# A change to a kernel

A Trainium2 kernel in Tile. Each change is traced through the code before it is run; then its result is given, and at the end why.

## The inputs

From the reference program:

~~~python
D_MODEL = 1024
BATCH = 1
SEQ = 256
DEPTH = 2
N_MIXERS = 2
N_POOL_GROUPS = 4
POOL_GROUP = D_MODEL // N_POOL_GROUPS
POOL_WINDOWS = (2, 4, 8, 16)
N_HEADS = 16
QK_NOPE = 64
QK_ROPE = 32
V_HEAD = 64
Q_LORA = D_MODEL // 4
KV_LORA = D_MODEL // 8
ROPE_THETA = 10000.0
D_FF = 11 * D_MODEL // 4
Q_BLOCK = 128
EPS = 1e-6
N_MOD = 9
N_POOL_LAYERS = (DEPTH + 1) // 2
N_MLA_LAYERS = DEPTH // 2
ATTN_SCALE = (QK_NOPE + QK_ROPE) ** -0.5
DEPTH_2 = 1
N_HEADS_A = 8
N_KV_HEADS_A = 2
HEAD_DIM_A = 64
IDX_HEADS = 8
IDX_DIM = 64
TOPK_MAX = 256
CONV_CH = 512
CONV_WIDTH = 31
N_MEM = 256
MEM_HEADS = 4
MEM_HEAD_DIM = 128
N_BRANCHES = 3
N_GROUPS = 4
EXPERTS_PER_GROUP = 8
N_EXPERTS = N_GROUPS * EXPERTS_PER_GROUP
TOP_K_INNER = 2
D_FF_EXPERT = 256
IN_COLS = sum(SPLIT_SIZES)
_drawn_inputs = setup_inputs
def setup_inputs(seed=0):
    out = dict(first_inputs(seed))
    for name, value in second_inputs(seed + 1).items():
        if name != "x":
            out[name + "_2"] = value
    return out
def setup_inputs(seed=0):
    import zlib
    import numpy as np
    out = dict(_drawn_inputs(seed))
    spreads = {}
    factors = {'pool_b': 2.883,
     'mla_q_norm': 4.269,
     'g_mix_2': 3.305,
     'b_gate_2': 8.0,
     'g_qa_2': 8.0,
     'g_ka_2': 8.0,
     'g_idx_k_2': 5.437,
     'conv_b_2': 8.0,
     'ln_g_2': 15.05,
     'ln_b_2': 37.712,
     'g_mem_2': 8.0,
     'g_qm_2': 8.0,
     'g_km_2': 8.0,
     'b_rg_2': 64.0,
     'b_re_2': 58.167,
     'g_ffn_2': 7.681}
    for name, (base, spread) in spreads.items():
        noise = np.random.default_rng([zlib.crc32(name.encode()), seed]).standard_normal(out[name].shape)
        drawn = base * np.exp(spread * noise) if base else spread * noise
        out[name] = __import__('jax').numpy.asarray(drawn.astype(out[name].dtype))
    for name, factor in factors.items():
        out[name] = (out[name] * factor).astype(out[name].dtype)
    return out
~~~

## The kernel

This version passes the check below. Parts that the changes do not touch are left out, as marked.

~~~python
from contextlib import ExitStack, contextmanager
import numpy as np
import concourse.bacc as bacc
import concourse.bass as bass
import concourse.tile as tile
from concourse import mybir
from concourse.bass_utils import run_bass_kernel_spmd
F32 = mybir.dt.float32
F32R = mybir.dt.float32r
AF = mybir.ActivationFunctionType
OP = mybir.AluOpType
AX = mybir.AxisListType
PSUM = bass.MemoryType.PSUM
S = 256
D = 1024
KT = D // 128
# ... lines 17 to 24 left out
GATE = 6
FILL = 4, 5, 6
WHOLE = 18
LINEAR = (0, 1), (2, 3), (4,), (5,), (6,), (7,), ()
SHARE = 2
SINGLE = 1000
# ... lines 31 to 33 left out
SCORES = 3, 5
ORDERS = "q q f s q d p q s d b", "q q f q d a q a d b"
WARM = 2, 2, 4, 2, 8
MAN = {mybir.EngineType.PE, mybir.EngineType.SP}
UNIT = 1024
BLK = 3 * UNIT
def late_units(l, s):
    out = [(c, l, s, j) for j in range(4) for c in "gu"] + [("o", l, s, 0)]
    for j in range(4, NJ):
        out += [("o", l, s, j - 3), ("g", l, s, j), ("u", l, s, j)]
    return out + [("o", l, s, NJ - i) for i in (3, 2, 1)]
# ... lines 45 to 51 stand in the diff
    return [units[i:i + 3] for i in range(0, len(units), 3)]
def spread(main, extra, first, last):
    out, k = list(main[:first]), 0
    for i in range(first, len(main)):
        want = min(len(extra), (i - first + 1) * len(extra) // (last - first))
        out += extra[k:want] + [main[i]]
        k = want
    return out
def mla_units():
    u = [("li", q) for q in range(4)] + [("ur", 0), ("un", 0), ("un", 1), ("uk", 0), ("uk", 1)]
    return u + [("uv", 0), ("uv", 1)] + [("mo", k) for k in range(8)]
def memory_units():
    return [("mem", 0), ("mem", 1)] + [("mk", q) for q in range(4)] + [("mv", q) for q in range(4)]
def mix_units():
    u = [("kv", q) for q in range(3)] + [(n, q) for n in ("qi", "qm", "qa") for q in range(4)]
    u += [("cv", i) for i in (0, 4, 1, 5, 2, 6, 3, 7)]
    u += [("br", 2, k) for k in range(4)] + [("gt", 16 + k) for k in range(8)]
    u += [("gt", k) for k in range(8)] + [("br", 0, k) for k in range(4)]
    u += [("gt", 8 + k) for k in range(8)] + [("br", 1, k) for k in range(4)]
    return u + [("wo", k) for k in range(8)]
def moe_blocks():
    out = [[("rt", 0)]]
    for e in range(N_EXP):
        out.append([("eu", e, q) for q in range(3)])
        out.append([("eu", e, 3)] + ([("ed", e - 2, 0), ("ed", e - 2, 1)] if e > 1 else []))
    return out + [[("ed", N_EXP - i, 0), ("ed", N_EXP - i, 1)] for i in (2, 1)]
def first_steps():
    return [(w[0], int(w[1:] or 0)) for w in FIRST.split()]
def first_unit(step, k):
    return {"s": [("ada", 0, KT + k)], "h": [("ada", 0, k)], "p": [("adp", 0, k)]}.get(step, [])
def plan():
    main, u = late_units(0, 0), []
    for step, k in first_steps():
        u += main[2 * k:2 * k + 2] if step == "c" else first_unit(step, k)
    u += spread(main[8:], ada_units(0, 16, 64), *SPREAD)
    u += [("pw", 0), ("pw", 1), ("pm", 0), ("pm", 1)]
# ... lines 88 to 93 left out
def packed(w, per):
# ... lines 95 to 97 left out
    for q in range(0, k, per):
# ... lines 99 to 101 left out
        out.append(u)
# ... lines 103 to 105 left out
def pool_window():
# ... lines 107 to 109 left out
    for g, w in enumerate(WINDOWS):
        lo, hi = np.clip(t - w // 2, 0, S), np.clip(t + w // 2, 0, S)
        cnt[g] = hi - lo
        m[:, g] = (t[:, None] >= lo) & (t[:, None] < hi)
# ... lines 114 to 116 left out
def unit_array(u, a):
# ... lines 118 to 126 left out
    if k == "adp":
# ... lines 128 to 133 left out
    if k == "pw":
        w = a["pool_w"][0][2 * u[1]:2 * u[1] + 2]
        return w.reshape(2, 2, 128, 256).transpose(2, 0, 1, 3).reshape(128, UNIT)
    if k == "pm":
# ... lines 138 to 140 left out
    if k in ("ur", "un"):
        w = a["mla_w_uq"][0]
        if k == "ur":
# ... lines 144 to 157 left out
    if k in ("kv", "qi", "qa", "qm", "cv", "gt"):
# ... lines 159 to 167 left out
        o = (1352 if k == "cv" else 2888) + u[1] * 128
# ... lines 169 to 176 left out
    if k == "rt":
# ... lines 178 to 197 left out
def col_array(a):
    out = []
    for name, w in COLS:
        out.append(np.reshape(a[name], (w, 128)).T)
    i = [n for n, _ in COLS].index("conv_w_2")
# ... lines 203 to 245 left out
class Feed:
    def __init__(self, b, stream, blocks, raw_bufs, unit_bufs):
        self.b, self.nc, self.stream, self.blocks = b, b.nc, stream, blocks
        self.R, self.U = raw_bufs, unit_bufs
        self.raw = [b.keep.tile([128, BLK], F32, name=f"raw{i}") for i in range(self.R)]
        self.hi, self.lo = (list(a) for a in zip(*(self.places(s) for s in range(self.U))))
# ... lines 252 to 258 left out
        for _ in range(min(self.R, len(blocks))):
            self.load()
    def load(self):
        i = self.loaded
        if i < len(self.blocks):
            n = len(self.blocks[i]) * UNIT
            step = UNIT if i < SINGLE else n
# ... lines 266 to 272 left out
    def src(self, k):
        i, q, _ = self.units[k]
        assert i < self.loaded
        return self.raw[i % self.R][:, q * UNIT:(q + 1) * UNIT]
    def can(self):
# ... lines 278 to 280 left out
        i, _, u = self.units[k]
# ... lines 282 to 310 left out
        for _ in range(n):
# ... lines 312 to 335 left out
    def more(self, pool, n):
        for s in range(self.U, self.U + n):
            for c, a in (("hi", self.hi), ("lo", self.lo)):
                a.append(pool.tile([128, UNIT], F32R, name=f"w{c}{s}"))
# ... lines 340 to 343 left out
    def whole(self, u):
        k = self.until(u)
        return self.src(k), lambda: self.finish(k)
    def as_float(self, u):
        s = self.slot_of[self.place[u]]
        a = [self.b.keep.tile([128, UNIT], F32, name=f"wf{c}", tag=f"w{c}{s}") for c in ("hi", "lo")]
        self.hi[s] = self.lo[s] = None
        return a
    def release(self, u):
        s = self.slot_of[self.place[u]]
        if self.hi[s] is None:
            self.hi[s], self.lo[s] = self.places(s)
        self.open.append(s)
    def places(self, s):
        return [self.b.keep.tile([128, UNIT], F32R, name=f"w{c}{s}", tag=f"w{c}{s}") for c in ("hi", "lo")]
    def held(self, u):
        s = self.slot_of[self.place[u]]
        return self.hi[s], self.lo[s]
COMMON = ("sqa", "sq", "sqh", "z", "ry", "gc", "shc", "scc", "rc", "rce")
class Build:
    def __init__(self, tc, ins, keep, psum):
        self.tc, self.nc, self.ins, self.keep = tc, tc.nc, ins, keep
        banks = [psum.tile([128, 512], F32, name=f"bank{i}") for i in range(8)]
        self.F, self.Y = banks[:4], banks[4:]
# ... lines 368 to 379 left out
        self.gate = []
# ... lines 381 to 391 left out
    def silu_c(self):
# ... lines 393 to 395 left out
        for k in range(KT):
            nc.tensor.matmul(self.Y[2 + k // 4][:, (k % 4) * 128:(k % 4 + 1) * 128], c[:, k:k + 1].to_broadcast([128, 128]),
                             self.const("ident"), start=k % 4 == 0, stop=True, skip_group_check=True)
        return lambda: [nc.scalar.copy(self.sc[:, i * 512:(i + 1) * 512], self.Y[2 + i]) for i in range(2)]
# ... lines 400 to 407 left out
    def streams(self, pool):
        self.stream = lambda name, dtype: pool.tile([128, KT, 258], dtype, name=name, tag=name)
        self.hh, self.hl = self.stream("hh", F32R), self.stream("hl", F32R)
        self.r = pool.tile([128, S], F32, name="r")
        for h in (self.hh, self.hl):
# ... lines 413 to 425 left out
    def behind(self):
        with ExitStack() as st:
            for i in self.gate:
# ... lines 429 to 436 left out
    def t(self, name, shape, dtype=F32, bufs=2, tag=None):
        if name in self.rings:
            self.rings[name].append(self.rings[name].pop(0))
            return self.rings[name][-1]
        pool = self.base if name in COMMON else self.tmp
        kw = {} if tag is None else {"tag": tag}
        return pool.tile([128] + list(shape), dtype, name=name, bufs=bufs, **kw)
    def ada_unit(self, u, raw):
        _, l, t = u
        self.nc.vector.scalar_tensor_tensor(raw, raw, 1.0, self.sc, op0=OP.mult, op1=OP.mult,
                                            accum_out=self.mod[l][:, t:t + 1])
    def mods(self, l, s, which, k=0, n=KT):
        o = s * 24 + which * 8 + k
        self.feed.until(("ada", l, o + n - 1))
        return self.mod[l][:, o:o + n], self.col("ada_b", l * 72 + o, n)
    def pre_cols(self, l, s, k=0, n=KT, into=None):
        nc = self.nc
        sh, sca = into or (self.t("shc", [KT]), self.t("scc", [KT]))
        a, b = sh[:, k:k + n], sca[:, k:k + n]
        m, bb = self.mods(l, s, 1, k, n)
        nc.vector.tensor_add(b, m, bb)
        nc.vector.scalar_tensor_tensor(b, b, 1.0, self.col("norm_g", (l * 6 + 2 * s) * 8 + k, n),
                                       op0=OP.add, op1=OP.mult)
        m, bb = self.mods(l, s, 0, k, n)
        nc.vector.tensor_add(a, m, bb)
        return sh, sca
    def post_cols(self, l, s, weight):
# ... lines 464 to 467 left out
        nc.vector.tensor_scalar(g, g, 1.0, weight, op0=OP.add, op1=OP.mult)
        nc.vector.tensor_mul(g, g, self.col("norm_g", (l * 6 + 2 * s + 1) * 8, 8))
        return g
    def rsqrt(self, v, n, name="rq"):
        nc = self.nc
        e, r = self.t(name + "e", [n]), self.t(name, [n])
        self.summed = nc.vector.tensor_scalar(e, v, EPS, None, op0=OP.add)
        nc.gpsimd.tensor_tensor(r, e, self.const("mhalf")[:, :n], op=OP.pow)
        return r
    def rstd_cols(self, parts, bank, const):
        nc, o = self.nc, self.const(const)
        for i, p in enumerate(parts):
            for b in range(2):
                nc.tensor.matmul(bank[:, b * 128:(b + 1) * 128], p[:, b * 128:(b + 1) * 128], o,
                                 start=b == 0 and i == 0, stop=i == len(parts) - 1, skip_group_check=True)
        return self.rsqrt(bank[:, 0:256:128], 2, "rc")
    def spread_cols(self, rc, bank, out=None):
        nc = self.nc
        for t in range(2):
            nc.tensor.matmul(bank[:, t * 128:(t + 1) * 128], rc[:, t:t + 1].to_broadcast([128, 128]),
                             self.const("ident"), start=t == 0, stop=True, skip_group_check=True)
        if out is not None:
# ... lines 490 to 508 left out
    def mm3(self, out, w, x, start, stop):
        nc = self.nc
        for i, (a, b) in enumerate(((w[0], x[0]), (w[1], x[0]), (w[0], x[1]))):
            nc.tensor.matmul(out, a, b, start=start and i == 0, stop=stop and i == 2,
                             skip_group_check=True)
    def split(self, hi, lo, src):
        self.nc.scalar.copy(hi, src)
        return self.nc.vector.tensor_sub(lo, src, hi.bitcast(F32))
    def split_scaled(self, hi, lo, src, scale):
        a = self.nc.scalar.activation(hi, src, AF.Copy, scale=scale)
        return a, self.nc.vector.scalar_tensor_tensor(lo, src, scale, hi.bitcast(F32), op0=OP.mult, op1=OP.subtract)
    def pair(self, name, shape, src, bufs=2):
        hi, lo = self.t(name + "h", shape, F32R, bufs), self.t(name + "l", shape, F32R, bufs)
        self.split(hi, lo, src)
        return hi, lo
    def h_at(self, k, c=slice(0, S)):
# ... lines 525 to 533 stand in the diff
        with self.tc.issue_after(after.ins):
            self.nc.scalar.activation(self.t("func", [1]), self.col("norm_g"), func)
# ... lines 536 to 542 stand in the diff
        both = self.tc.manual_schedule(engines={mybir.EngineType.DVE, mybir.EngineType.Activation})
        if rc is None:
# ... lines 545 to 574 stand in the diff
            self.gate = []
        fill[1]()
    def ffn(self, l, s, pre=None):
        nc, f, F, Y = self.nc, self.feed, self.F, self.Y
        w, act = {}, {}
        def bank(j):
            return F[j % 4]
        def pairs(j):
            return (F[2 * j:2 * j + 2] if j < 2 else Y[2 * (j % 2):2 * (j % 2) + 2])
        def take(j):
            for c in "gu":
                w[c, j] = f.take((c, l, s, j))
        def part(j, i, k):
            c = slice(k * 128, (k + 1) * 128)
            wt = w["gu"[i], j]
            if pre:
                out, x, start = pairs(j)[i][:, :258], self.h_at(k, slice(0, 258)), k == 0
            else:
                out, x, start = bank(j)[:, i * S:(i + 1) * S], self.h_at(k), k == 0 and i == 0
            self.mm3(out, (wt[0][:, c], wt[1][:, c]), x, start, k == KT - 1)
        def evac(j):
            sg, av = self.t("sg", [S]), self.t("av", [S])
            if pre:
                sw, gu = self.t("sw", [2]), self.t("gu", [2, S])
                for i in range(2):
                    ps = pairs(j)[i]
                    nc.scalar.copy(sw[:, i:i + 1], ps[:, S:S + 1])
                    nc.vector.tensor_mul(gu[:, i], ps[:, :S], self.r)
                nc.scalar.activation(sg, gu[:, 0], AF.Silu, bias=sw[:, 0:1])
                nc.vector.scalar_tensor_tensor(av, gu[:, 1], sw[:, 1:2], sg, op0=OP.add, op1=OP.mult)
# ... lines 605 to 607 left out
            act[j] = self.pair("a", [S], av, 3)
        def gemm2(j):
            wt = f.take(("o", l, s, j))
            a = act.pop(j)
            for d in range(KT):
                c = slice(d * 128, (d + 1) * 128)
                self.mm3(self.yt(d), (wt[0][:, c], wt[1][:, c]), a, j == 0 and d % 2 == 0, j == NJ - 1)
            f.free()
        if pre:
            for j in range(2):
                take(j)
            for k in range(KT):
                for j in range(2):
                    for i in range(2):
                        part(j, i, k)
# ... lines 623 to 625 left out
            rc = self.rstd_cols(parts, Y[2], "o1024")
            for i in range(2):
                for k in range(KT):
                    part(2, i, k)
                if i == 0:
                    self.spread_cols(rc, Y[3], self.r)
            f.free(2)
            take(3)
            for i in range(2):
                for k in range(KT):
                    part(3, i, k)
            f.free(2)
            self.gate = [self.summed]
            self.Y, self.F = F, Y
        else:
            self.first_chunks(take, part)
# ... lines 642 to 644 left out
        for j in range(4, NJ):
# ... lines 646 to 648 left out
            for k in range(KT):
                for i in range(2):
                    part(j, i, k)
# ... lines 652 to 658 left out
    def shift_column(self, k):
        w, done = self.feed.whole(("adp", 0, k))
        out = self.Y[2][:, k:k + 1]
        for i in range(KT):
            self.nc.tensor.matmul(out, w[:, i * 128:(i + 1) * 128], self.cc[:, i:i + 1], start=i == 0, stop=i == KT - 1,
                                  skip_group_check=True)
        done()
        return out
    def first_chunks(self, take, part):
        nc, f = self.nc, self.feed
        xr, one = self.t("xr", [KT, S], bufs=1), self.t("one", [KT], bufs=1)
        z = {}
        def modulated(k, sh, sca):
            z[k] = self.t("z", [S], bufs=2)
            for out in (self.h_at(k)[0], z[k]):
                nc.scalar.activation(out, xr[:, k], AF.Identity, bias=sh, scale=sca)
        def products(k, js):
            for j in js:
                for i in range(2):
                    part(j, i, k)
        with self.tc.manual_schedule(engines={mybir.EngineType.DVE, mybir.EngineType.Activation}):
            nc.vector.tensor_scalar(one, self.col("ada_b", KT, KT), 1.0, None, op0=OP.add)
# ... lines 681 to 684 left out
            for step, k in first_steps():
                if step == "q":
                    rc = self.rstd_cols(parts, self.Y[0], "o1024")
                elif step == "r":
                    self.spread_cols(rc, self.Y[1], self.r)
                elif step == "c":
                    take(k)
                elif step == "p":
                    shift = self.shift_column(k)
                else:
                    f.until(first_unit(step, k)[0])
                    shift = self.mod[0][:, k:k + 1]
                if waiting is not None:
                    hi, lo = self.h_at(waiting)
                    nc.vector.tensor_sub(lo, z.pop(waiting), hi.bitcast(F32))
                    products(waiting, chunks)
                    ready.append(waiting)
                    waiting = None
                if step == "c":
                    for q in ready:
                        products(q, [k])
                    chunks.append(k)
                if step in "hp":
                    sh, sca = self.t("sh0", [1]), self.t("sc0", [1])
                    nc.vector.tensor_mul(xr[:, k], self.x[:, k], self.r)
                    nc.vector.tensor_scalar(sca, self.mods(0, 0, 1, k, 1)[0], one[:, k:k + 1], self.col("norm_g", k),
                                            op0=OP.add, op1=OP.mult)
                    nc.vector.tensor_add(sh, shift, self.col("ada_b", k))
                    modulated(k, sh, sca)
                    waiting = k
            hi, lo = self.h_at(waiting)
            nc.vector.tensor_sub(lo, z.pop(waiting), hi.bitcast(F32))
            products(waiting, chunks)
        f.free(8)
    def yt(self, d):
        return self.Y[d // 2][:, (d % 2) * S:(d % 2 + 1) * S]
    def y2(self, q):
        return self.Y[q].rearrange("p (a b) -> p a b", a=2)
# ... lines 723 to 734 stand in the diff
        tok = [slice(0, 128), slice(128, 256)]
        G = (F[2], F[3]), (Y[0], Y[1])
        sw = self.t("psw", [2, 512], bufs=1)
        for q in range(2):
            nc.scalar.copy(sw[:, q], F[q])
        rcount = self.t("rcount", [4, S], bufs=1)
        nc.scalar.dma_start(rcount, self.ins["rcount"])
        bs = self.t("pbs", [KT], bufs=1)
        nc.vector.tensor_mul(bs, self.col("pool_b", 0, 8), self.col("pool_scale", 0, 8))
# ... lines 744 to 764 stand in the diff
        def mean(g):
            for d in range(2):
                for b in range(2):
                    c = slice(b * 128, (b + 1) * 128)
                    nc.tensor.matmul(total[:, c], sq[g][:, d, c], self.const("o1024"), start=g == 0 and d == 0 and b == 0,
                                     stop=g == 3 and d == 1, skip_group_check=True)
        for g in range(4):
# ... lines 772 to 782 stand in the diff
                last = nc.vector.scalar_tensor_tensor(y[:, k], ps[:, d * S:(d + 1) * S], self.col("pool_scale", k),
                                                      rcount[:, g], op0=OP.mult, op1=OP.mult)
                nc.scalar.activation(sq[g][:, d], y[:, k], AF.Square, bias=bs[:, k:k + 1])
        self.gate = [last]
# ... lines 787 to 795 stand in the diff
        nc = self.nc
        if isinstance(table, str):
            tab = self.const(table).rearrange("p (c t h) -> p c t h", c=2, t=2)
            table = [[tab[:, c, t] for c in range(2)]] * 2
        wide = lambda a: a[:, None, :].to_broadcast([128, heads, half])
        x = src[:, :, :half], src[:, :, half:]
        for c, op in ((0, OP.subtract), (1, OP.add)):
            a, b = (self.t(n, [256], bufs=self.rope_bufs, tag=n)[:, :heads * half].rearrange("p (h d) -> p h d", h=heads)
                    for n in ("ra", "rb"))
            nc.vector.tensor_mul(a, x[c], wide(table[c][0]))
            nc.vector.tensor_mul(b, x[1 - c], wide(table[1 - c][1]))
            nc.vector.tensor_tensor(out[:, :, c * half:(c + 1) * half], a, b, op=op)
    def softmax(self, src, cols):
# ... lines 809 to 813 left out
        for b in range(2):
            nc.scalar.activation(p[:, b], src[:, b], AF.Exp, bias=nb[:, b:b + 1], scale=cols[:, b:b + 1],
                                 accum_out=sm[:, b:b + 1])
        nc.vector.reciprocal(rs, sm)
        for b in range(2):
            if b < self.share:
                nc.scalar.activation(p[:, b], p[:, b], AF.Copy, scale=rs[:, b:b + 1])
# ... lines 821 to 823 left out
    def by_key(self, p, bank):
        pt = bank.rearrange("p (a b) -> p a b", a=2)
        for kt in range(2):
            for b in range(2):
                self.transposed(pt[:, kt, b * 128:(b + 1) * 128], p[:, b, kt * 128:(kt + 1) * 128])
        out = self.t("pt", [2, S], bufs=self.pt_bufs)
        self.nc.scalar.copy(out, pt)
# ... lines 831 to 834 left out
    def mla_shift(self):
        def piece(n):
            for q in (2 * n, 2 * n + 1):
                w = self.feed.take(("li", q), True)
                for k in (2 * q, 2 * q + 1):
                    c = slice((k % 2) * 416, (k % 2 + 1) * 416)
                    self.mm3(self.F[0][:, :416], self.shift_at(k), (w[0][:, c], w[1][:, c]), k == 0, k == KT - 1)
        return lambda: piece(0), lambda: piece(1)
    def mla(self):
        nc, f, F, Y = self.nc, self.feed, self.F, self.Y
        tok = [slice(0, 128), slice(128, 256)]
        parts = self.squares(self.xs, 2)
        for k in range(KT):
            w = f.held(("li", k // 2))
            rhs = tuple(p[:, (k % 2) * 416:(k % 2 + 1) * 416] for p in w)
            for out, x in ((F[1], self.h_at(k, tok[0])), (F[2], self.h_at(k, tok[1]))):
                self.mm3(out[:, :416], x, rhs, k == 0, k == KT - 1)
            if k % 2:
                f.release(("li", k // 2))
            if k == 2:
                f.until(("uk", 1))
            if k == KT - 2:
                rc = self.rstd_cols(parts, F[3], "o1024")
                self.gate = [self.summed]
                f.until(("uv", 0))
        two = lambda name, shape: tuple(self.t(name + c, shape, F32R, 1) for c in "hl")
# ... lines 861 to 864 left out
        nc.scalar.copy(sw, F[0][:, :416])
        self.table(AF.Exp, self.squared)
        for c in (slice(0, 256), slice(256, 416)):
            for t in range(2):
                nc.vector.scalar_tensor_tensor(lat[:, t, c], F[1 + t][:, c], rc[:, t:t + 1], sw[:, c],
                                               op0=OP.mult, op1=OP.add)
# ... lines 871 to 873 left out
        for c in range(2):
            nc.scalar.activation(cqT[:, c], Y[0][:, c * S:(c + 1) * S], AF.Copy, scale=self.col("mla_q_norm", c))
        ss = self.t("lss", [2, 2], bufs=1)
        jk = self.t("ljk", [S], bufs=1)
        for i, (c, n) in enumerate(((slice(256, 384), 128), (slice(0, 256), 256))):
            for t in range(2):
                nc.scalar.activation(jk[:, :n], lat[:, t, c], AF.Square, scale=float(n) ** -0.5,
                                     accum_out=ss[:, i, t:t + 1])
        rr = self.rsqrt(ss.rearrange("p a b -> p (a b)"), 4)
        nc.vector.tensor_scalar(rq, rr[:, 2:4], ATT_SCALE, None, op0=OP.mult)
        w, done = f.whole(("ur", 0))
        for t in range(2):
            for k in range(2):
                nc.tensor.matmul(Y[2 + t], cqT[:, k, tok[t]], w[:, k * 512:(k + 1) * 512], start=k == 0, stop=k == 1)
# ... lines 888 to 894 left out
        for t in range(2):
# ... lines 896 to 898 left out
            twice = kr[:, t][:, None].to_broadcast([128, 2, 32])
            self.split(k2[:, t, :, 0], k2[:, t, :, 1], twice)
        for t in range(2):
            self.transposed(Y[1][:, tok[t]], kv[:, t])
        self.split(*kvT, Y[1][:, :S])
# ... lines 904 to 908 left out
        nc.scalar.copy(krT, Y[1][:, S:])
# ... lines 910 to 918 left out
        for h in range(19):
# ... lines 920 to 928 left out
            if h < 16:
                self.gate = [st.scores(h)]
# ... lines 931 to 947 left out
    def attend_stages(self, kv, cqT, kvT, krT, qr, rq):
        b, nc, f = self, self.nc, self.feed
        F, Y = self.F, self.Y
        tok = [slice(0, 128), slice(128, 256)]
        un = [f.whole(("un", k)) for k in range(2)]
# ... lines 953 to 955 left out
        of = lambda w, h: tuple(a[:, (h % 8) * 128:(h % 8 + 1) * 128] for a in w[h // 8])
        class Stages:
            def qn(self, m, bank=QN):
                c = slice(m * 128, (m + 1) * 128)
                for k in range(2):
                    nc.tensor.matmul(bank[:, :S], un[k][0][:, c], cqT[:, k], start=k == 0, stop=k == 1)
# ... lines 962 to 986 left out
            def scores(self, h):
                ps, q = S2[h % 2], ql[h // 2]
                for t in range(2):
                    out = ps[:, t * S:(t + 1) * S]
                    b.mm3(out, (q[0][:, h % 2, tok[t]], q[1][:, h % 2, tok[t]]), kvT, t == 0, False)
                    nc.tensor.matmul(out, qt[h // 2][:, h % 2, tok[t]], krT, start=False, stop=True,
                                     skip_group_check=True)
# ... lines 994 to 1027 left out
    def whole_tile(self, ps, unit, x, start=True):
        w, done = self.feed.whole(unit)
        for k in range(KT):
            self.nc.tensor.matmul(ps, w[:, k * 128:(k + 1) * 128], x[k], start=start and k == 0, stop=k == KT - 1,
                                  skip_group_check=True)
# ... lines 1033 to 1039 left out
    def mem_unit(self, k, src):
        nc, u = self.nc, self.feed.units[k][2]
        s = self.feed.slot_of[k]
        hi, lo = self.feed.hi[s], self.feed.lo[s]
# ... lines 1044 to 1047 left out
        for i in (0, 2):
            first = u[1] == 0 and i == 0
# ... lines 1050 to 1053 left out
    def mem_products(self, name, banks):
# ... lines 1055 to 1057 left out
        def part(q):
# ... lines 1059 to 1091 left out
    def turn_tiles(self, dst, src, banks, scale=None):
        for q in range(2):
# ... lines 1094 to 1100 left out
            else:
                _, last = self.split_scaled(*parts, banks[q], scale)
        return last
    def mixer(self, rc, rcm):
        nc, f, F, Y = self.nc, self.feed, self.F, self.Y
        tok = [slice(0, 128), slice(128, 256)]
# ... lines 1107 to 1130 left out
        def gate(k, bank):
            ps = bank[:, (k % 2) * S:(k % 2 + 1) * S]
            if 16 <= k < WHOLE:
                self.whole_tile(ps, ("gt", k), xn)
            else:
                self.feature_tile(ps, ("gt", k), xp)
            nc.scalar.activation(self.gates[:, k % 8], ps, AF.Tanh, scale=0.5, bias=hb[:, k:k + 1])
        def gated(dst, q):
# ... lines 1139 to 1228 left out
        with self.phase("late"):
            oa = two("oa", [4, S], "C")
            bias, ident = self.t("bias", [2, S], F32R, 1), self.t("identr", [128], F32R, 1)
# ... lines 1232 to 1234 left out
            def scores(i):
# ... lines 1236 to 1240 left out
                nc.tensor.matmul(ps, ident, bias.rearrange("p a b -> p (a b)"), start=False, stop=True,
                                 skip_group_check=True)
                p[i] = self.softmax(ps.rearrange("p (a b) -> p a b", a=2), rqa[:, :, i])
            def values(i):
# ... lines 1245 to 1247 left out
                for kt in range(2):
                    nc.tensor.matmul(out, vp[g][:, kt], a[:, kt], start=g == 0 and kt == 0, stop=g == 1 and kt == 1,
                                     skip_group_check=True)
# ... lines 1251 to 1254 left out
            hi, lo = self.stream("hl", F32R), self.stream("hh", F32R)
# ... lines 1256 to 1278 left out
            F = self.F
# ... lines 1280 to 1351 left out
        self.whole_tile(bank[:, half * S:(half + 1) * S], ("cv", i + 4 * half), x, not half)
# ... lines 1353 to 1372 left out
        nc.scalar.activation(ps, ps, AF.Relu, scale=0.125)
# ... lines 1374 to 1384 left out
        for _ in range(8):
# ... lines 1386 to 1394 left out
    def conv_norm(self, y, squares, ob, bank, bank2, fill):
# ... lines 1396 to 1407 left out
        rc = self.rstd_cols(sq, bank2, "o512")
# ... lines 1409 to 1419 left out
    def first_of(self, v, shape, name):
        nc = self.nc
        m, c, lo = self.small(name + "m", shape[:-1]), self.small(name + "c", shape), self.small(name + "l", shape[:-1])
# ... lines 1423 to 1441 left out
        for i, step in enumerate(steps):
# ... lines 1443 to 1447 left out
        for step in steps:
# ... lines 1449 to 1454 left out
        ps = O[2][:, :2 * N_EXP]
        nc.tensor.matmul(ps[:, :N_EXP], self.const("before"), mask[:, 0], start=True, stop=True, skip_group_check=True)
        nc.tensor.matmul(ps[:, N_EXP:], self.const("ones"), mask[:, 0], start=False, stop=False, skip_group_check=True)
        nc.tensor.matmul(ps[:, N_EXP:], self.const("before"), mask[:, 1], start=False, stop=True, skip_group_check=True)
# ... lines 1459 to 1461 left out
    def weights(self, gl, og, gm, o1, m1, o2, m2):
        nc = self.nc
        ng, gs, ge = self.small("rng", [2]), self.small("rgs", [2]), self.small("rge", [2, 4])
# ... lines 1465 to 1488 left out
        ps = O[2][:, :2 * N_EXP]
        nc.tensor.matmul(ps, self.const("ones"), n.rearrange("p t e -> p (t e)"), start=True, stop=True)
        nl = self.small("nl", [1])
        nc.vector.tensor_reduce(nl, ps, axis=AX.X, op=OP.add)
        nc.vector.tensor_copy(self.n_late, nl)
    def moe(self):
        nc, f, O, B = self.nc, self.feed, self.Y, self.F
        tok = [slice(0, 128), slice(128, 256)]
# ... lines 1497 to 1506 left out
        def slots(lo, hi):
            e, n = slice(lo, hi), hi - lo
            for t in range(2):
                last = nc.vector.tensor_tensor(
# ... lines 1511 to 1513 left out
        with self.phase("route"):
# ... lines 1515 to 1524 left out
            with self.tc.manual_schedule(engines={mybir.EngineType.DVE, mybir.EngineType.Activation}):
# ... lines 1526 to 1545 left out
                rc = self.rstd_cols(parts, O[1], "o1024")
# ... lines 1547 to 1570 left out
    def experts(self, h2, oh, rows, then):
        nc, f, O, B = self.nc, self.feed, self.Y, self.F
        xt, yb = {}, {}
        Y = B[2:]
# ... lines 1575 to 1588 left out
        def up(e, q):
# ... lines 1590 to 1598 left out
            if q == 3:
                us[e] = self.t("us", [512], bufs=2)
                nc.scalar.copy(us[e], B[e % 2])
# ... lines 1602 to 1607 left out
        def fold(e):
            ts = B[e % 2].rearrange("p (a b) -> p a b", a=4)
            for i in range(4):
                nc.tensor.matmul(ts[:, i], us[e][:, i * 128:(i + 1) * 128], self.const("fold"),
                                 start=i == 0, stop=True, skip_group_check=True)
# ... lines 1613 to 1616 left out
            self.split(act[e % 2][0][:, :, o], act[e % 2][1][:, :, o], av)
        def place(p, G):
            sel = self.t("sel", [2, 2, SLOTS], F32R, 2)
            ident = self.const("ident")[:, :2 * N_EXP].rearrange("p (a e) -> p a e", a=2)[:, :, 2 * p:2 * p + 2]
            nc.scalar.copy(sel, ident[:, :, :, None].to_broadcast([128, 2, 2, SLOTS]))
            sel = sel.rearrange("p a e s -> p a (e s)")
            for i, (c, part) in enumerate(((1, 0), (0, 0), (0, 1))):
                nc.tensor.matmul(G[:, S * (i > 0):S * (i > 0) + S], sel[:, c], rows[part], start=i == 0, stop=i != 1,
                                 skip_group_check=True)
            s, c = self.t("sct", [S], F32R, 2), self.t("scw", [1], bufs=2)
            nc.vector.tensor_scalar(s, G[:, :S], self.const("slot"), None, op0=OP.is_equal)
            nc.vector.scalar_tensor_tensor(self.t("scj", [S], bufs=1), G[:, S:], 1.0, s.bitcast(F32), op0=OP.mult, op1=OP.mult,
                                           accum_out=c)
            return s, c
        def down(e, i):
            w = f.take(("ed", e, i))
            a = act[e % 2]
            for n, (x, y) in enumerate(((0, 0), (1, 0), (0, 1))):
# ... lines 1635 to 1642 left out
        def weigh(p, h):
# ... lines 1644 to 1646 left out
            yh, yl = self.hh[:, q, o:o + 128], self.hl[:, q, o:o + 128]
            y4 = Y[h].rearrange("p (a b) -> p a b", a=4)
            nc.scalar.activation(yh, y4, AF.Copy, scale=c)
            nc.vector.scalar_tensor_tensor(yl, y4, c, yh.bitcast(F32), op0=OP.mult, op1=OP.subtract)
        def scatter(p, h):
            o = (p % 2) * 128
            for d in range(4 * h, 4 * h + 4):
                out = O[d // 2][:, (d % 2) * S:(d % 2 + 1) * S]
                for i, y in enumerate((self.hh, self.hl)):
                    nc.tensor.matmul(out, y[:, d, o:o + 128], placed[p][0], start=p == 0 and d % 2 == 0 and i == 0,
                                     stop=p == N_EXP // 2 - 1 and i == 1, skip_group_check=True)
        self.gate = []
# ... lines 1659 to 1664 left out
        orders = [o.split() for o in ORDERS] * (N_EXP // 2)
        orders += "f d p d".split(), "d d s s".split(), "s s".split()
# ... lines 1667 to 1687 left out
    def overflow(self, h2, late, blocks):
# ... lines 1689 to 1703 left out
        for e in range(N_EXP):
# ... lines 1705 to 1709 left out
            nc.tensor.matmul(cw, self.const("ident")[:, e:e + 1].to_broadcast([128, 128]), lT, start=True, stop=True)
            for m in range(4):
                out = B[2 + m // 2][:, (m % 2) * S:(m % 2 + 1) * S]
                for k in range(KT):
                    c = (k % 2) * 512 + m * 128
                    nc.tensor.matmul(out, w[:, k // 2, c:c + 128], hT[:, k], start=m % 2 == 0 and k == 0,
                                     stop=k == KT - 1, skip_group_check=True)
# ... lines 1717 to 1720 left out
            nc.vector.tensor_mul(a, a, cw[:, None, :].to_broadcast([128, 2, S]))
            for i in range(2):
                for d in range(KT):
                    out = O[d // 2][:, (d % 2) * S:(d % 2 + 1) * S]
                    nc.tensor.matmul(out, w[:, 4 + i, d * 128:(d + 1) * 128], a[:, i],
                                     start=e == 0 and i == 0 and d % 2 == 0, stop=e == N_EXP - 1 and i == 1,
                                     skip_group_check=True)
# ... lines 1728 to 1734 left out
def body(tc, ins, out, stop=None):
    nc = tc.nc
    with tc.tile_pool(name="keep", bufs=1) as keep, tc.tile_pool(name="ps", bufs=1, space=PSUM) as psum, \
# ... lines 1738 to 1743 left out
                nc.sync.dma_start(out[:, 2 * q:2 * q + 2], o)
        b.streams(t0)
        rcx, rcm = t0.tile([128, 2], F32, name="rcx"), t0.tile([128, 2], F32, name="rcm")
        b.memsq = t0.tile([128, 2, S], F32, name="memsq")
        b.msq = t0.tile([128, 2, S], F32, name="msq")
        with tc.tile_pool(name="t1", bufs=1) as b.base:
            b.tmp = b.base
            b.first_loads(b.base)
            b.feed = Feed(b, ins["stream"], plan(), 3, 6)
            with b.phase("f0"):
                b.feed.more(b.tmp, EXTRA)
# ... lines 1755 to 1775 stand in the diff
                b.ffn(0, 1, pre)
            pre = step(0, 2, 0.5, b.y2, ("u", 1, 0, 1))
            if stop == "x3":
                return dump(b.xs)
            with b.phase("f2"):
                b.ffn(1, 0, pre)
            step(1, 0, 0.5, b.y2, ("li", 3), b.mla_shift())
            if stop == "x4":
                return dump(b.xs)
            with b.phase("mla"):
                b.mla()
                pre = step(1, 1, 1.0, b.y2, ("u", 1, 1, 1))
            if stop == "x5":
                return dump(b.xs)
            with b.phase("f3"):
                b.ffn(1, 1, pre)
            F, Y = b.F, b.Y
# ... lines 1793 to 1795 left out
            def fill2():
                for part in mk[2:] + mv:
                    part()
            b.post(b.y2, b.post_cols(1, 2, 0.5), b.col("g_mix_2", 0, 8), (mk[1], fill2), False)
# ... lines 1800 to 1811 left out
        with tc.tile_pool(name="t3", bufs=1) as b.base:
# ... lines 1813 to 1818 left out
            blocks = [ins["stream"][i] for i in range(len(b.feed.blocks))]
            with b.phase("late"), tc.If(nc.values_load(b.n_late[0:1, 0:1], min_val=0, max_val=2 * S) > 0):
                b.overflow(h2, late, blocks[-2 * N_EXP - 2:])
def layout(a):
# ... lines 1823 to 1825 left out
    for i, blk in enumerate(p):
        for q, u in enumerate(blk):
            st[i, :, q * UNIT:(q + 1) * UNIT] = unit_array(u, a)
    tiles = lambda x: np.ascontiguousarray(x.T.reshape(KT, 128, S).transpose(1, 0, 2))
    out = {
        "stream": st,
# ... lines 1832 to 1850 left out
~~~

## The check

Each version is built for the chip and then run in the instruction-level simulator with its race detector on. The run must end, and the outputs must be finite and agree with the reference within bounds. A version can fail by a data race, a semaphore race, a deadlock, NaN or inf, wrong values, a read of memory that it has not written, or a refusal by the build. The simulator fills memory that was never written with NaN and refuses most reads of bytes that still belong to an earlier tile. Tile gives a tile its slot at its first write; tiles of one tag take their slots in the order in which the code first writes them, while other ready work may be reordered; a deadlock over slots is found when the kernel is built.

## Change 1, to the kernel above

~~~diff
--- before.py
+++ after.py
@@ -45,7 +45,7 @@
 def ada_units(l, lo, hi):
     return [("ada", l, t) for t in range(lo, hi)]
 def is_whole(u):
-    return u[0] in ("adp", "cv", "rt", "ur", "un") or u[0] == "gt" and 16 <= u[1] < WHOLE
+    return u[0] in ("adp", "pw", "cv", "rt", "ur", "un") or u[0] == "gt" and 16 <= u[1] < WHOLE
 def needs_place(u):
     return u[0] != "ada" and not is_whole(u)
 def threes(units):
@@ -525,9 +525,12 @@
         return self.hh[:, k, c], self.hl[:, k, c]
     def shift_at(self, k):
         return tuple(h[:, k, S:S + 1].to_broadcast([128, 128]) for h in (self.hh, self.hl))
-    def shift_cols(self, sh):
+    def shift_cols(self, sh, whole=False):
         nc = self.nc
         sh = sh[:, :, None]
+        if whole:
+            nc.vector.tensor_copy(self.hw[:, :, S:S + 1], sh)
+            return
         nc.scalar.copy(self.hh[:, :, S:S + 1], sh)
         nc.vector.tensor_sub(self.hl[:, :, S:S + 1], sh, self.hh[:, :, S:S + 1].bitcast(F32))
     def table(self, func, after):
@@ -536,7 +539,7 @@
     def warm(self, n, bank):
         for _ in range(n):
             self.nc.tensor.matmul(bank[:, :S], self.const("ones"), self.con[:, :S], start=True, stop=True)
-    def post(self, y2, g, sca, fill=(), gated=True, rc=None):
+    def post(self, y2, g, sca, fill=(), gated=True, rc=None, bias=None, whole=False):
         nc = self.nc
         self.gate = []
         fill = fill or (lambda: self.warm(WARM[0], self.F[3]), lambda: self.warm(WARM[1], self.F[2]))
@@ -545,30 +548,35 @@
             rc = self.rstd_cols(self.squares(y2, 2), self.F[2], "o1024")
         fill[0]()
         ry = self.t("ry", [S], bufs=1)
-        gy = self.t("gy", [S], bufs=1)
-        nc.scalar.activation(gy, y2(0)[:, 0], AF.Copy, scale=g[:, 0:1])
+        if bias is None:
+            y0 = self.t("gy", [S], bufs=1)
+            nc.scalar.copy(y0, y2(0)[:, 0])
         self.table(AF.Silu, self.squared)
         self.spread_cols(rc, self.F[3])
         z = {}
         def lo_part(k):
-            hi, lo = self.h_at(k)
-            d = nc.vector.scalar_tensor_tensor(lo, self.x[:, k], sca[:, k:k + 1], hi.bitcast(F32),
-                                               op0=OP.mult, op1=OP.subtract)
-            self.gate += [d] * (k == GATE)
+            if not whole:
+                hi, lo = self.h_at(k)
+                d = nc.vector.scalar_tensor_tensor(lo, self.x[:, k], sca[:, k:k + 1], hi.bitcast(F32),
+                                                   op0=OP.mult, op1=OP.subtract)
+                self.gate += [d] * (k == GATE)
         with both:
             for k in range(KT):
                 z[k] = self.t("z", [S], bufs=2)
+                r = ry if k else self.F[3][:, :S]
+                y = y2(k // 2)[:, k % 2]
+                if bias is None:
+                    nc.vector.tensor_mul(z[k], y if k else y0, r)
+                else:
+                    nc.vector.scalar_tensor_tensor(z[k], y, bias[:, k:k + 1], r, op0=OP.add, op1=OP.mult)
                 if k == 0:
-                    nc.vector.tensor_mul(z[k], gy, self.F[3][:, :S])
                     nc.scalar.copy(ry, self.F[3][:, :S])
-                else:
-                    nc.vector.scalar_tensor_tensor(z[k], y2(k // 2)[:, k % 2], g[:, k:k + 1], ry,
-                                                   op0=OP.mult, op1=OP.mult)
                 if k > 1:
                     lo_part(k - 2)
-                nc.vector.tensor_add(self.x[:, k], self.x[:, k], z[k])
-                a = nc.scalar.activation(self.h_at(k)[0], self.x[:, k], AF.Copy, scale=sca[:, k:k + 1])
-                self.gate += [a] * (k == 0)
+                d = nc.vector.scalar_tensor_tensor(self.x[:, k], z[k], g[:, k:k + 1], self.x[:, k], op0=OP.mult, op1=OP.add)
+                a = nc.scalar.activation(self.hw[:, k, :S] if whole else self.h_at(k)[0], self.x[:, k], AF.Copy,
+                                         scale=sca[:, k:k + 1])
+                self.gate += [a] * (k == 0) + [d] * (whole and k == GATE)
             lo_part(KT - 2)
             lo_part(KT - 1)
         if not gated:
@@ -723,12 +731,14 @@
     def pool_part(self, out, x, kt):
         g, k = kt // 2, kt % 2
         c = ((g % 2) * 2 + k) * 256
-        self.mm3(out[g // 2][:, (g % 2) * S:(g % 2 + 1) * S], x,
-                 tuple(p[:, c:c + 256] for p in self.feed.held(("pw", g // 2))), g % 2 == 0 and k == 0, k == 1)
+        self.nc.tensor.matmul(out[g // 2][:, (g % 2) * S:(g % 2 + 1) * S], x, self.pool_w[g // 2][0][:, c:c + 256],
+                              start=g % 2 == 0 and k == 0, stop=k == 1, skip_group_check=True)
     def pool_shift(self):
+        self.hw, self.pool_w = self.stream("hh", F32), {}
         def piece(q):
+            self.pool_w[q] = self.feed.whole(("pw", q))
             for kt in range(4 * q, 4 * q + 4):
-                self.pool_part(self.F[:2], self.shift_at(kt), kt)
+                self.pool_part(self.F[:2], self.hw[:, kt, S:S + 1].to_broadcast([128, 128]), kt)
         return lambda: piece(0), lambda: piece(1)
     def pool(self):
         nc, f, F, Y = self.nc, self.feed, self.F, self.Y
@@ -744,21 +754,21 @@
         parts = self.squares(self.xs, 2)
         for kt in range(KT):
             for t in range(2):
-                self.pool_part(G[t], self.h_at(kt, tok[t]), kt)
+                self.pool_part(G[t], self.hw[:, kt, tok[t]], kt)
             if kt == 2:
                 f.until(("u", 0, 1, 0))
             if kt % 4 == 3:
-                f.release(("pw", kt // 4))
+                self.pool_w[kt // 4][1]()
             if kt == KT - 2:
                 rc = self.rstd_cols(parts, Y[2], "o1024")
+        self.hh = self.stream("hh", F32R)
         self.warm(WARM[4], Y[3])
-        gs = [(self.t(f"ps{t}h", [2, 512], F32R, 1), self.t(f"ps{t}l", [2, 512], F32R, 1)) for t in range(2)]
+        gs = []
         for q in range(2):
-            v = [self.t("pg", [512], bufs=2) for _ in range(2)]
+            v = [self.t("pg%d" % t, [512], bufs=2) for t in range(2)]
             for t in range(2):
                 nc.vector.scalar_tensor_tensor(v[t], G[t][q], rc[:, t:t + 1], sw[:, q], op0=OP.mult, op1=OP.add)
-            for t in range(2):
-                self.split(gs[t][0][:, q], gs[t][1][:, q], v[t])
+            gs.append([self.pair(f"ps{t}", [512], v[t], 1) for t in range(2)] if q else [[a] for a in v])
         pm = [f.take(("pm", t))[0] for t in range(2)]
         y, sq = self.t("py", [KT, S], bufs=1), {}
         total = Y[0]
@@ -772,11 +782,13 @@
             ps = (Y[3], F[0], F[1], Y[2])[g]
             for d in range(2):
                 for t in range(2):
-                    for i in range(2):
+                    part = gs[g // 2][t]
+                    to = pm[t][:, g * S:(g + 1) * S]
+                    for i, a in enumerate(part):
                         c = (g % 2) * S + d * 128
-                        nc.tensor.matmul(ps[:, d * S:(d + 1) * S], gs[t][i][:, g // 2, c:c + 128],
-                                         pm[t][:, g * S:(g + 1) * S], start=d == 0 and t == 0 and i == 0,
-                                         stop=t == 1 and i == 1, skip_group_check=True)
+                        nc.tensor.matmul(ps[:, d * S:(d + 1) * S], a[:, c:c + 128], to if g > 1 else to.bitcast(F32),
+                                         start=d == 0 and t == 0 and i == 0, stop=t == 1 and i == len(part) - 1,
+                                         skip_group_check=True)
             sq[g] = self.t("psq", [2, S], bufs=4)
             for d in range(2):
                 k = 2 * g + d
@@ -787,9 +799,7 @@
         for g in range(4):
             mean(g)
         f.free(2)
-        for k in range(KT):
-            nc.scalar.activation(y[:, k], y[:, k], AF.Identity, bias=bs[:, k:k + 1])
-        return y, self.rsqrt(total[:, 0:256:128], 2, "rc")
+        return y, bs, self.rsqrt(total[:, 0:256:128], 2, "rc")
     def transposed(self, out, src):
         self.nc.tensor.transpose(out, src, self.const("ident"))
     def rope(self, out, src, table, t, heads, half):
@@ -1755,21 +1765,21 @@
                 b.ffn(0, 0)
             if stop == "ffn0":
                 return dump(b.y2)
-            def step(l, s, weight, y2, first, fill=(), rc=None):
+            def step(l, s, weight, y2, first, fill=(), rc=None, bias=None, whole=False):
                 b.feed.until(first)
                 g = b.post_cols(l, s, weight)
                 l, s = (l, s + 1) if s < 2 else (l + 1, 0)
                 pre = b.pre_cols(l, s)
-                b.shift_cols(pre[0])
-                b.post(y2, g, pre[1], fill, rc=rc)
+                b.shift_cols(pre[0], whole)
+                b.post(y2, g, pre[1], fill, rc=rc, bias=bias, whole=whole)
                 return pre
-            pre = step(0, 0, 0.5, b.y2, ("pm", 1), b.pool_shift())
+            pre = step(0, 0, 0.5, b.y2, ("pm", 1), b.pool_shift(), whole=True)
             b.later_loads(b.squared)
             if stop == "x1":
                 return dump(b.xs)
             with b.phase("pool"):
-                y, rc = b.pool()
-                pre = step(0, 1, 1.0, lambda q: y[:, 2 * q:2 * q + 2], ("u", 0, 1, 1), rc=rc)
+                y, bias, rc = b.pool()
+                pre = step(0, 1, 1.0, lambda q: y[:, 2 * q:2 * q + 2], ("u", 0, 1, 1), rc=rc, bias=bias)
             if stop == "x2":
                 return dump(b.xs)
             with b.phase("f1"):
~~~

### Trace

1. The diff, hunk by hunk.
- `is_whole` gains "pw": pool weight units stay F32 in a raw block and take no hi/lo slot.
- `shift_cols` gains a `whole` path that writes column S of `self.hw`.
- `post` moves `g` out of z, adds `bias` and `whole`, and writes `self.hw[:, k, :S]` or `h_at(k)[0]`.
- `pool_part` and `pool_shift` use one F32 matmul per product on `pool_w` and `hw`. `hw` is `self.stream("hh", F32)`, tag "hh".
- `pool` drops the releases, calls the stored `done` functions and makes a new `self.hh = self.stream("hh", F32R)`. It keeps half 0 of `gs` as F32 and splits half 1.
- The window products loop over one or two parts, with a bitcast of `pm` for g 0 and 1.
- The final Identity pass over y is gone, and `bs` is returned.
- `step` passes the new arguments on.

2. Is the raw block of "pw" still in place when it is used? `step` runs `feed.until(("pm", 1))`, and only afterwards does the fill call `whole(("pw", q))`, which returns `src(k)`. At kt == 2 the code asks for ("u", 0, 1, 0). The units from pw0 are pw0, pw1, pm0, pm1, g0, u0, six in all; in blocks of three they span at most three blocks, and R = 3. The bodies of `can` and `until` are left out. `mla` also passes over the whole units "un" with `until(("uk", 1))` and finishes them later. No printed line contradicts the use.

3. Slots: pw0 and pw1 no longer take two of the six places, so demand falls to pm0, pm1, g0, u0. `pool` still takes the two pm units and calls `f.free(2)`. Both `done` calls are made, at kt 3 and kt 7.

4. Are the weight indices right? `unit_array` gives (128, group, k, 256), and `c = ((g % 2) * 2 + k) * 256` runs 0, 256, 512, 768. For kt = 0, g = 0 and k = 0; for kt = 5, g = 2, k = 1, c = 256, bank `out[1]` half 0, start False; for kt = 7, c = 768 and stop is set. The first matmul in each bank has start, and the second half finds its bits clear and overwrites, which is the Trainium skill's PSUM idiom for groups sharing a bank. Both operands are F32.

5. Who writes `hw` before its reads? The argument `b.pool_shift()` is evaluated before `step` enters, so `hw` exists when `shift_cols` writes column 256. `post` writes columns 0 to 255 for every k. The fill reads column 256 and `pool` reads 0 to 255. Nothing reads column 257 of `hw`. Between those writes and the end of `pool`, `h_at` is not evaluated on the printed lines, since both uses in `post` sit behind `whole`. The first write of `hw` waits for the release of the old `hh`, whose printed accessors are the matmuls of `ffn(0, 0)`; these are already issued.

6. Arithmetic in `post`. For k = 0 without bias, z = y0 * r with y0 in SBUF and r = `F[3]` in PSUM: one PSUM tensor input. For k = 4, y is in PSUM and `ry` in SBUF. With bias, y is the SBUF tile "py" and r is in PSUM only for k = 0. Then x = z * g + x, elementwise in place. The pool result is (y + bs) * r * g, and the mean of squares already takes `bias=bs[:, k:k + 1]`. The value matches the removed Identity pass.

7. Window products: for g = 0 and 1, `gs[0][t]` is a one-item list, so i is only 0, and stop falls at t = 1. For g = 3, `gs[1][t]` is the hi/lo pair, c = 256 or 384, and stop falls at i = 1. The slice ends at 512 at most. F32 meets F32 for g < 2, and F32R meets F32R for g > 1. The hi part of `pm` alone serves, as before.

8. What does the new `self.hh` hold when `ffn(0, 1, pre)` reads it? The tile is [128, 8, 258]. `shift_cols` in step(0, 1) writes `self.hh[:, :, S:S + 1]`, column 256. `post` writes `self.h_at(k)[0]`, whose default slice is 0 to 255. In `ffn` with `pre`, each `part` uses `self.h_at(k, slice(0, 258))`, which is columns 0 to 257. For k = 0 the very first matmul streams column 257 of the new `hh`.

9. Who writes column 257? Before the change one `hh` tile served from `streams` through all these layers, and `streams` has `for h in (self.hh, self.hl):`, whose body is left out. The printed later writers never reach column 257, so the filling that the first version needs must stand in the left-out setup. That loop runs once, over the original objects. The printed `self.stream` lambda only returns `pool.tile(...)` and fills nothing. `hl` is kept, so its column 257 stays valid. The new `hh` gets no such write in the hunk that makes it, in `step` or in `post`.

10. Could the old bytes serve? The tag has one buffer, so original `hh`, `hw` and new `hh` share addresses, and column 257 physically may still hold the first tile's filling. `hw` never writes it either. Those bytes belong to an earlier tile, and the check refuses such a read. PSUM column 257 is not used by `evac`, which reads `ps[:, :S]` and column S, but the refusal comes at the operand read. The left-out lines in `ffn` cannot be seen; nothing printed suggests a refill, and the head of `pool` stands before the new tile exists.

11. Remaining places: `bs` and "py" live inside the pool phase, where step(0, 1) also runs. The first write of the new `hh` comes after all `hw` reads in `pool`, so no slot cycle is seen. The gate lists receive instructions in both modes.

12. Weighed: the feed, the indices, the matmul operand types and the formulas hold on the printed lines. One fault is met on every schedule: the first gate product of `ffn(0, 1, pre)` reads column 257 of a fresh `hh` tile that nothing printed has written. The forecast is a refused read of bytes that still belong to the earlier tile. NaN is second, if the bytes count as unwritten and are let through.

Verdict before the run: it reads memory that it has not written, or goes out of bounds (chance of passing: 7 in 100).

### Result

The version read memory that it had not written, or went out of bounds.

~~~text
RuntimeError: Attempt to read data for sbuf tensor hh_2500 (id: 197) accessed memory that's potentially conflicting with
  - hh_78 (line 409, 
~~~

## Trying a fix

Steps 8 to 10 found this fault: `hh_2500` fits the fresh `hh`, and `hh_78`, made at line 409 in `streams`, is the earlier tile whose bytes still fill column 257. The message is cut after "line 409,". The new tile needs that column written where it is made.

~~~diff
--- before.py
+++ after.py
@@ -763,4 +763,5 @@
                 rc = self.rstd_cols(parts, Y[2], "o1024")
         self.hh = self.stream("hh", F32R)
+        nc.vector.tensor_copy(self.hh[:, :, S + 1:], self.hl[:, :, S + 1:].bitcast(F32))
         self.warm(WARM[4], Y[3])
         gs = []
~~~

The new `hh` gets column 257 from `hl`, which is never remade before this point and whose column 257 `ffn` already read in the passing version. Columns 0 to 256 keep their writers, so the gate products read only written bytes. The copy becomes the first write of the slot and waits for the products that read `hw`, which the window sums need anyway. No space is added. A race or a value error that the refusal hid remains the main risk. Chance of passing: 83 in 100.

The patched version passed the check.

The run confirms that column 257 of the fresh `hh` was the missing write; the patched version was not run on a chip. The patch cures the fault and keeps the whole change. It costs one small copy on the Vector engine and ties the new column to the contents of `hl`, whose own filling stands on a left-out line. `shift_cols` could instead write columns 256 and 257 of `hh` when `whole` is false.

## Why change 1 failed

The rule comes from the check: it refuses most reads of bytes that still belong to an earlier tile. In the passing kernel one `hh` tile lived from `streams` on, so a single filling served every `ffn` call with `pre`. That filling was presumably done under `for h in (self.hh, self.hl):`, whose body is left out.

On a chip (not run) a stale column 257 of the moving operand affects only output column 257. The printed `evac` reads `ps[:, :S]` and `ps[:, S:S + 1]`, never that column. By the printed lines only the checker objects.

The trace in hindsight. Steps 8 to 10 decided it. One detail of step 5 is false: the matmuls are not the only printed accessors of the old `hh`, since `first_chunks` also writes it in `modulated` and reads it through `hi.bitcast(F32)` in `tensor_sub`. Those accesses too are issued before `hw` is written, so the step's conclusion stands. The result settles step 10's doubt whether a left-out line refills the column, and step 12's question whether the read would be refused or give NaN: it was refused. Steps 2 and 3 (raw blocks and slots) rested partly on the left-out bodies of `can` and `until`. Step 9 inferred the original filling from a left-out loop body. The patched version keeps the feed changes, so the accesses that steps 2 and 3 left open passed the simulator there. It also reads column 257 of `hl` as the source of its copy, which fits step 9's remark that this column stays valid.

To carry over. When a change replaces one long-lived tile by a new tile, list every column that later reads cover, padding included, and find a write to each under the new tile; a one-time fill of the old tile does not carry over.
